# A change to a kernel

A Trainium2 kernel in Tile. Each change is traced through the code before it is run; then its result is given, and at the end why.

## The inputs

From the reference program:

~~~python
D_MODEL = 1024
BATCH = 1
SEQ = 2048
DEPTH = 1
D_MIX = D_MODEL
RWKV_WIDTH = D_MIX // 2
RWKV_HEAD_DIM = 64
RWKV_HEADS = RWKV_WIDTH // RWKV_HEAD_DIM
DECAY_LORA = 64
ICLR_LORA = 64
GATE_LORA = 128
GLA_V_WIDTH = D_MIX - RWKV_WIDTH
GLA_HEADS = 4
GLA_DV = GLA_V_WIDTH // GLA_HEADS
GLA_DK = GLA_DV // 2
GLA_K_WIDTH = GLA_HEADS * GLA_DK
GLA_GATE_LORA = 16
GLA_TAU = 16.0
GLA_CHUNK = 16
N_GROUPS = 4
EXPERTS_PER_GROUP = 8
N_EXPERTS = N_GROUPS * EXPERTS_PER_GROUP
TOP_K = 2
D_EXPERT = 512
MOE_BLOCK = 128
RMS_EPS = 1e-6
RWKV_GN_EPS = 64e-5
RWKV_SPLITS = (RWKV_WIDTH, RWKV_WIDTH, RWKV_WIDTH, DECAY_LORA, DECAY_LORA, ICLR_LORA, ICLR_LORA, GATE_LORA)
GLA_SPLITS = (GLA_K_WIDTH, GLA_K_WIDTH, GLA_V_WIDTH, GLA_GATE_LORA, GLA_GATE_LORA, GLA_V_WIDTH)
RWKV_COLS = sum(RWKV_SPLITS)
D_IN_PROJ = RWKV_COLS + sum(GLA_SPLITS)
kernel_name = 'bidir_hybrid_rwkv7_gla_hmoe'
~~~

The reference program's inputs, by name, type and shape:

~~~text
x: float32 [1, 2048, 1024]
ln1_w: float32 [1, 1024]
w_in: float32 [1, 1024, 3488]
rw_mu: float32 [1, 1920]
rw_w0_f: float32 [1, 512]
rw_w2_f: float32 [1, 64, 512]
rw_w0_b: float32 [1, 512]
rw_w2_b: float32 [1, 64, 512]
rw_a0_f: float32 [1, 512]
rw_a2_f: float32 [1, 64, 512]
rw_a0_b: float32 [1, 512]
rw_a2_b: float32 [1, 64, 512]
rw_g2: float32 [1, 128, 512]
rw_k_k: float32 [1, 512]
rw_k_a: float32 [1, 512]
rw_r_k: float32 [1, 8, 64]
rw_ln_w: float32 [1, 512]
rw_ln_b: float32 [1, 512]
gla_gw2_f: float32 [1, 16, 256]
gla_gb_f: float32 [1, 256]
gla_gw2_b: float32 [1, 16, 256]
gla_gb_b: float32 [1, 256]
gla_norm_w: float32 [1, 512]
w_out: float32 [1, 1024, 1024]
ln2_w: float32 [1, 1024]
moe_w_coarse: float32 [1, 1024, 4]
moe_b_coarse: float32 [1, 4]
moe_w_fine: float32 [1, 1024, 32]
moe_b_fine: float32 [1, 32]
moe_w_gate: float32 [1, 32, 1024, 512]
moe_w_up: float32 [1, 32, 1024, 512]
moe_w_down: float32 [1, 32, 512, 1024]
ln_f_w: float32 [1024]
~~~

## The kernel

This version passes the check below. Parts that the changes do not touch are left out, as marked.

~~~python
# ... lines 1 to 5 stand in the diff
from concourse._compat import with_exitstack
from concourse.masks import make_identity
F32 = mybir.dt.float32
F16 = mybir.dt.float16
F32R = mybir.dt.float32r
I32 = mybir.dt.int32
AF = mybir.ActivationFunctionType
ALU = mybir.AluOpType
AX = mybir.AxisListType
PSUM = bass.MemoryType.PSUM
DRAM = bass.MemoryType.DRAM
T = 2048
D = 1024
NT = T // 128
CH = 64
NCH = T // CH
NP = 4
# ... lines 23 to 26 left out
VECS = [("rw_mu", 15), ("rw_w0_f", 4), ("rw_w0_b", 4), ("rw_a0_f", 4),
        ("rw_a0_b", 4), ("rw_k_k", 4), ("rw_k_a", 4), ("rw_r_k", 4), ("rw_ln_w", 4),
        ("rw_ln_b", 4), ("gla_gb_f", 2), ("gla_gb_b", 2), ("gla_norm_w", 4), ("ln2_w", 8)]
NV = sum(n for _, n in VECS)
VOFF = {}
_o = 0
for _n, _c in VECS:
    VOFF[_n] = _o
    _o += _c
@with_exitstack
def tile_kernel(ctx, tc, I, out, dbg=None, stop=99):
    nc = tc.nc
# ... lines 39 to 45 stand in the diff
    sVT = dram.tile([NT, 128, 512], F32, name="sVT")
    sY = dram.tile([NT, 128, NP, 128], F32, name="sY")
    sW = dram.tile([NP, 2, 2, 64, 1024], F32, name="sW")
    sQ = dram.tile([NP, 2, 2, 64, 1024], F32, name="sQ")
    sLT = dram.tile([8, 128, 4, 256], F16, name="sLT")
    sGQ = dram.tile([NT, 128, 4, 256], F32, name="sGQ")
    sGV = dram.tile([NT, 128, 512], F32, name="sGV")
    sGL = dram.tile([64, T], F32, name="sGL")
    sGM = dram.tile([128, 4, NT, 2], F32, name="sGM")
    sOG = dram.tile([NT, 128, 4, 128], F32, name="sOG")
    sGO = dram.tile([NT, 128, 512], F32, name="sGO")
    sX2 = dram.tile([NT, 128, D], F32, name="sX2")
    sH = dram.tile([T, 2 * D], F16, name="sH")
    sT = dram.tile([2048 + 128, 32], I32, name="sT")
    sYb = dram.tile([2 * T, D], F32, name="sYb")
# ... lines 61 to 67 left out
    fdec = const.tile([128, 2, NP, NCH + 1], F32, name="fdec")
    vec = const.tile([128, NV], F32, name="vec")
    oms = const.tile([128, 15], F32, name="oms")
    kks = const.tile([128, NP], F32, name="kks")
    hm = const.tile([128, 15], F32, name="hm")
    hw0 = const.tile([128, 2, NP], F32, name="hw0")
    ha0 = const.tile([128, 2, NP], F32, name="ha0")
    hka = const.tile([128, NP], F32, name="hka")
    oka = const.tile([128, NP], F32, name="oka")
# ... lines 77 to 83 left out
        V.tensor_scalar(v, ss, scale, eps, op0=ALU.mult, op1=ALU.add)
        S.activation(y, v, AF.Sqrt)
        V.reciprocal(y, y)
        V.scalar_tensor_tensor(u, y, v, y, op0=ALU.mult, op1=ALU.mult)
        V.tensor_scalar(u, u, -0.5, 1.5, op0=ALU.mult, op1=ALU.add)
        V.tensor_tensor(y, y, u, op=ALU.mult)
        return y
    pool = lambda name, bufs=1, **kw: tc.tile_pool(name=name, bufs=bufs, reuse_waits="tile", **kw)
    p4, pxs = ExitStack(), ExitStack()
# ... lines 93 to 97 left out
    def split(wh, wl, src):
        S.activation(wh, src, AF.Copy, scale=SW)
        V.scalar_tensor_tensor(wl, src, SW, wh, op0=ALU.mult, op1=ALU.subtract)
    def weights(c0, wh, wl, n=128):
        for q in range(2):
            wr = wp.tile([128, 512], F32, name="wr", bufs=3).rearrange("p (k c) -> p k c", c=128)
            nc.sync.dma_start(wr[:, :, :n], I["w_in"][0, q * 512:(q + 1) * 512, c0:c0 + n].rearrange("(k p) c -> p k c", p=128))
            split(wh[:, 4 * q:4 * q + 4, 0:n], wl[:, 4 * q:4 * q + 4, 0:n], wr[:, :, :n])
    wsh = wp.tile([128, 4, 8, 128], F16, name="wsh", bufs=1)
    wsl = wp.tile([128, 4, 8, 128], F16, name="wsl", bufs=1)
    place = iter(range(1 << 20))
    def halves(c0):
        i = next(place) % 4
        weights(c0, wsh[:, i], wsl[:, i])
        return wsh[:, i], wsl[:, i]
    def block(wt, j):
        ps = pp.tile([128, 512], F32, name="ip")
        o = slice(j * 512, (j + 1) * 512)
# ... lines 116 to 121 left out
    def pull(gen, n=1):
        for _ in range(n):
            if next(gen, 0) == 0:
                return True
    pr = ExitStack()
# ... lines 127 to 130 left out
    def stream(cts, fin):
        wts = [halves(ct * 128) for ct in cts]
        old = None
        for j in range(5):
            pf, qt = [], []
            for i in range(3):
                if j < 4:
                    p = lo.tile([128, 514], F32, name=f"pf{i}", bufs=2)
                    q = pch.tile([128, 512], F32, name=f"ch{i}")
                    ps = yield from block(wts[i], j)
                    S.activation(p[:, 1:513], ps, AF.Copy, scale=IS2)
                    S.activation(q, ps, AF.Identity, scale=oms[:, cts[i]:cts[i] + 1])
                    if j == 0:
                        G.memset(p[:, 0:1], 0.0)
                    else:
                        G.tensor_copy(p[:, 0:1], old[0][i][:, 512:513])
                    pf.append(p)
                    qt.append(q)
                if j > 0:
                    po, qo = old[0][i], old[1][i]
                    if j < 4:
                        G.tensor_copy(po[:, 513:514], pf[i][:, 1:2])
                    else:
                        G.memset(po[:, 513:514], 0.0)
                    s = sb.tile([128, 512], F32, name="s")
                    G.tensor_tensor(s, po[:, 0:512], po[:, 2:514], op=ALU.add)
# ... lines 157 to 166 left out
    for d, sg in ((0, 1), (1, -1)):
        for hf in range(2):
            rr = slice(64 * hf, 64 * hf + 64)
            for q, base in ((0, -1), (1, 0)):
                G.affine_select(out=mG[d][rr, 64 * q:64 * q + 64], in_=rmask[rr, 0:64], pattern=[[sg, 64]],
                                compare_op=ALU.is_ge, fill=0.0, base=base, channel_multiplier=-sg)
    rm0 = rmask.rearrange("p (c t) -> p c t", t=CH)[:, :, 0:1]
# ... lines 174 to 177 left out
    def low(j, tiles):
        for i, z in enumerate(tiles[0:2]):
# ... lines 180 to 182 left out
            S.activation(hl[:, 0], z, AF.Copy, scale=LSC)
# ... lines 184 to 189 left out
        S.activation(z, z, AF.Tanh, scale=0.5)
        V.tensor_scalar(z, z, 0.5, 0.5, op0=ALU.mult, op1=ALU.add)
        for pi in range(NP):
# ... lines 193 to 195 left out
            S.activation(gs, ps, AF.Copy)
            nc.sync.dma_start(sBG[j * 4:(j + 1) * 4, :, 0, pi, :].rearrange("c p t -> p c t"),
                              gs.rearrange("p (c t) -> p c t", t=128))
    with pool("p0", 2) as p0:
# ... lines 200 to 202 left out
        def x_load(t):
            xts[t] = p0.tile([128, D], F32, name="xt", bufs=NX)
# ... lines 205 to 207 left out
        l1b = p0.tile([128, D], F32, name="l1b", bufs=1)
# ... lines 209 to 211 left out
        for t in range(NT):
# ... lines 213 to 215 left out
            sq = p0.tile([128, D], F32, name="sq", bufs=1)
# ... lines 217 to 220 left out
            o = slice(t * 128, (t + 1) * 128)
            for hf in range(2):
                pt = pm.tile([128, 512], F32, name=f"gr{hf}")
                for k in range(4):
                    c = (hf * 4 + k) * 128
                    P.transpose(pt[:, k * 128:(k + 1) * 128], xt[:, c:c + 128], idf)
                split(xh[:, hf * 4:hf * 4 + 4, o], xl[:, hf * 4:hf * 4 + 4, o], pt.rearrange("p (k t) -> p k t", t=128))
            if t == TV + 1:
                nc.scalar.dma_start(g2, I["rw_g2"][0])
            if t == TL:
                for i, nme in enumerate(("rw_w2_f", "rw_w2_b", "rw_a2_f", "rw_a2_b")):
# ... lines 232 to 234 left out
                    S.activation(lwh[:, i], t_, AF.Copy, scale=SW)
                    V.scalar_tensor_tensor(lwl[:, i], t_[0:64], SW, lwh[0:64, i], op0=ALU.mult, op1=ALU.subtract)
            if t == TV:
                rows = p0.tile([NV, 128], F32, name="vrows", bufs=1)
# ... lines 239 to 246 left out
                V.tensor_scalar(kks, VS("rw_k_k", NP), 256.0, None, op0=ALU.mult)
# ... lines 248 to 256 left out
        for _ in L0:
            pass
    psa = ExitStack()
    sa = psa.enter_context(pool("sa", 2))
    def scan_ops(d, pi, bi, r, k, kk, lt):
        o = slice((bi % 2) * 256, (bi % 2) * 256 + 256)
        cs = slice(pi * 128, (pi + 1) * 128)
        c4 = slice(4 * bi, 4 * bi + 4)
# ... lines 265 to 272 left out
        V.tensor_scalar(L, L, 0.5, 0.5, op0=ALU.mult, op1=ALU.add)
        V.tensor_tensor_scan(L, rmask, L, 0.0, op0=ALU.mult, op1=ALU.add)
        EP = sb.tile([128, 4, CH + 1], F32, name="EP")
        EM = sb.tile([128, 4, CH + 1], F32, name="EM")
        sp = lambda z: z.rearrange("p (c t) -> p c t", t=CH)
        for E, sc in ((EP, -KAP), (EM, KAP)):
            G.memset(E[:, :, 0:1], 1.0)
            S.activation(E[:, :, 1:CH + 1], sp(L), AF.Exp, scale=sc)
        V.tensor_copy(fdec[:, d, pi, bi * 4 + 1:bi * 4 + 5], EP[:, :, CH])
        kd = sb.tile([128, 256], F32, name="kd", bufs=4)
        V.tensor_scalar(kd, ta, hka[:, pi:pi + 1], oka[:, pi:pi + 1], op0=ALU.mult, op1=ALU.add)
        G.tensor_tensor(kd, kd, k[:, o], op=ALU.mult)
        O = sb.tile([128, 4, 4, CH], F32, name="O")
        lo_, hi_ = slice(0, CH), slice(1, CH + 1)
        if d == 0:
            ib, ik, ea, er, eb = 0, 1, EP[:, :, lo_], EP[:, :, hi_], EM[:, :, hi_]
        else:
            ib, ik, ea, er, eb = 1, 0, EM[:, :, hi_], EM[:, :, lo_], EP[:, :, lo_]
        V.scalar_tensor_tensor(O[:, :, ib, :], sp(ta), 1.0, sp(kk[:, o]), op0=ALU.add, op1=ALU.mult)
        V.tensor_tensor(O[:, :, ib, :], O[:, :, ib, :], eb, op=ALU.mult)
# ... lines 293 to 299 stand in the diff
        gt = sa.tile([128, 4, 2, 128], F32, name="gt")
        for hh in range(2):
            rr = slice(64 * hh, 64 * hh + 64)
            pg_ = pm.tile([128, 4, 128], F32, name=f"gr{hh}")
            for c in range(4):
                P.matmul(pg_[:, c, :], O[rr, c, 0:2, :], O[rr, c, 2:4, :], start=True, stop=True)
            V.tensor_tensor(gt[:, :, hh, :], pg_, mG[d][:, None, :].to_broadcast([128, 4, 128]), op=ALU.mult)
        h2 = slice(2 * pi, 2 * pi + 2)
        nc.sync.dma_start(sG[d][c4, :, h2, :].rearrange("c p h t -> p c (h t)"), gt.rearrange("p c h t -> p c (h t)"))
        for bk in range(2):
            r0 = 64 * d + 32 * bk
            nc.sync.dma_start(sW[pi, d, bk, bi * 8:bi * 8 + 8, :].rearrange("b (i j) -> i b j", j=32),
# ... lines 312 to 317 left out
        G.tensor_tensor(bks, O[:, :, 0:2, :].rearrange("p c a t -> p c (a t)"),
                        fdec[:, d, pi, f0:f0 + 4].unsqueeze(2).to_broadcast([128, 4, 128]), op=ALU.mult)
        return bks
    def tokmajor(d, pi, bi, bks):
        c4 = slice(4 * bi, 4 * bi + 4)
# ... lines 323 to 325 left out
        bt = sa.tile([128, 4, 128], F32, name="bt")
        S.activation(bt, pt, AF.Copy)
        nc.sync.dma_start(sBT[d][c4, :, pi, :].rearrange("c p x -> p c x"), bt)
    def inverse(d, pi, go):
        wb = sa.tile([128, 32, 32], F32, name="wb", bufs=1)
        nc.sync.dma_start(wb, sW[pi, d].rearrange("k b (i j) -> (k b) i j", j=32))
        yield
        qb = sa.tile([128, 32, 32], F32, name="qb", bufs=1)
        G.memset(qb, 0.0)
        G.memset(qb.rearrange("p a b -> p (a b)")[:, 0:1024:33], 1.0)
        tb = sa.tile([128, 16 * 16], F32, name="tb", bufs=1)
        if d == 0:
            steps = [(u, slice(0, u), slice(u, 32)) for u in range(31, 0, -1)]
        else:
            steps = [(u, slice(u + 1, 32), slice(0, u + 1)) for u in range(31)]
        for u, ra, ca in steps:
            m, n = ra.stop - ra.start, ca.stop - ca.start
            t_ = tb[:, 0:m * n].rearrange("p (a b) -> p a b", b=n)
            V.tensor_tensor(t_, wb[:, ra, u:u + 1].to_broadcast([128, m, n]), qb[:, u:u + 1, ca].to_broadcast([128, m, n]), op=ALU.mult)
# ... lines 345 to 347 left out
        S.activation(wb.rearrange("p j i -> p i j"), qb, AF.Copy)
# ... lines 349 to 351 left out
        dst = sG[d][:, 64 * d:64 * d + 64, 2 * pi:2 * pi + 2, 0:64]
        for bk in range(2):
            for hh in range(2):
                nc.sync.dma_start(dst[:, 32 * bk:32 * bk + 32, hh, 32 * bk:32 * bk + 32],
                                  qb[64 * bk + hh:64 * bk + 64:2])
        qq = []
        for i in range(2):
            z = sa.tile([128, 16, 32], F32, name=f"q{i}", bufs=1)
            for q in range(4):
                nc.sync.dma_start(z[32 * q:32 * q + 32], sQ[pi, d, i, 16 * q:16 * q + 16].rearrange("b (i j) -> i b j", j=32))
            qq.append(z)
# ... lines 363 to 365 left out
        for i in range(2):
            yield
            ps = pm.tile([128, 16, 32], F32, name="ms")
            for b in range(16):
                for q in range(4):
                    rr = slice(32 * q, 32 * q + 32)
                    P.matmul(ps[rr, b, :], src[0][rr, b, :], src[1][rr, b, :], start=True, stop=True)
            z = sa.tile([128, 16, 32], F32, name="zo", bufs=1)
            S.activation(z, ps, AF.Copy)
            src = (z, qq[1])
        for q in range(4):
            for hh in range(2):
                nc.sync.dma_start(
                    dst[8 * q:8 * q + 8, 32 * d:32 * d + 32, hh, 32 - 32 * d:64 - 32 * d].rearrange("c i j -> i c j"),
                    src[0][32 * q:32 * q + 32].rearrange("i (c h) j -> i c h j", h=2)[:, :, hh, :])
    G.memset(fdec[:, :, :, 0:1], 1.0)
    ready = {}
    def operands(pi):
        def fin(j, tiles):
# ... lines 385 to 399 left out
            S.activation(vt, ps, AF.Copy)
            nc.scalar.dma_start(sVT[j * 4:j * 4 + 4, :, pi * 128:(pi + 1) * 128].rearrange("t p c -> p t c"),
# ... lines 402 to 404 left out
    def gate(h):
        wt = halves(1920 + 1056 + h * 128)
        for j in range(4):
            ps = yield from block(wt, j)
# ... lines 409 to 415 left out
    def decay_low():
        wc = wsh[:, next(place) % 4]
        weights(1920 + 1024, wc[:, :, 0:32], wc[:, :, 32:64], 32)
        for j in range(4):
            ps = pp.tile([128, 512], F32, name="ip")
            o = slice(j * 512, (j + 1) * 512)
            for k in range(8):
                P.matmul(ps[0:64], wc[:, k, 0:64], xh[:, k, o], start=(k == 0), stop=False, skip_group_check=True)
            yield
            for k in range(8):
                P.matmul(ps[0:32], wc[:, k, 0:32], xl[:, k, o], start=False, stop=(k == 7), skip_group_check=True)
# ... lines 427 to 430 left out
    def streams():
        for pi in range(NP):
            yield from operands(pi)
        yield from decay_low()
        for h in range(4):
            yield from gate(h)
# ... lines 437 to 442 left out
    units = [(pi, bi, d) for pi in range(NP) for bi in range(8) for d in range(2)]
    st = {}
    def first(pi, bi, d):
        if d == 0:
            st["lt"] = sb.tile([128, 4, 256], F16, name="lt")
            nc.scalar.dma_start(st["lt"], sLT[bi])
            st["kd"] = []
        k, r, v, kk = ready[pi, bi // 2]
        O, kd = scan_ops(d, pi, bi, r, k, kk, st["lt"])
        st["kd"].append(kd)
        return O
    def bonus(pi, bi, kds):
        k, r, v, kk = ready[pi, bi // 2]
        o = slice((bi % 2) * 256, (bi % 2) * 256 + 256)
        kf, kb = kds
        G.tensor_tensor(kf, kf, kb, op=ALU.add)
# ... lines 459 to 464 left out
    O = first(*units[0])
    for u, (pi, bi, d) in enumerate(units):
        if bi == 0 and d == 0:
            gos.append([sa.tile([128, 16, 32], F32, name=f"go{z}") for z in range(2)])
        kds = st["kd"]
        if u + 1 < len(units):
            On = first(*units[u + 1])
        pull(A)
        bks = gram(d, pi, bi, O, gos[pi][d])
# ... lines 474 to 480 left out
        O = On
# ... lines 482 to 487 left out
    pge = ExitStack()
# ... lines 489 to 500 left out
    def decays(j, pd):
        c4 = slice(4 * j, 4 * j + 4)
        gl = ge.tile([64, 512], F32, name="gl")
        nc.sync.dma_start(gl, sGL[:, j * 512:(j + 1) * 512])
        A_ = ge.tile([128, 4, 512], F32, name="A", bufs=2)
        B_ = ge.tile([128, 4, 512], F32, name="B", bufs=2)
        dec[j] = A_, B_
        gmx = ge.tile([128, 4, 4, 2], F32, name="gmx", bufs=2)
# ... lines 509 to 515 left out
        S.activation(A_, A_, AF.Exp, scale=-1.0)
        yield
        S.activation(A_, A_, AF.Ln, bias=1.0)
        yield
        for i, (tl, d) in enumerate(un):
# ... lines 521 to 527 left out
            else:
                V.tensor_scalar(gmx[:, i, :, 1], a3[:, :, 127], -1.0, None, op0=ALU.mult)
                G.tensor_tensor(b, b, a, op=ALU.subtract)
                src = b3
            V.tensor_copy(gmx[:, i, :, 0], src[:, :, 63])
            V.tensor_tensor(b3, src, gmx[:, i, :, 0:1].to_broadcast([128, 4, 128]), op=ALU.subtract)
            for hh in range(2):
                nc.sync.dma_start(sGM[64 * d:64 * d + 64, 2 * tl + hh, c4], gmx[64 * hh:64 * hh + 64, i])
# ... lines 536 to 541 left out
    for _ in A:
        pull(nxt)
    for _ in nxt:
        pass
    pr.close()
    CAP = 160
    HTB = 1
    NSLOT = 2048 + 128
    wcol = const.tile([128, NT, 2], F32, name="wcol")
    ovl = const.tile([1, 3, 64], I32, name="ovl")
    bcast = lambda a, n: bass.AP(tensor=a.tensor, offset=a.offset, ap=[[0, 128], [1, n]])
    cq = ctx.enter_context(pool("cq", 3))
    p3 = ExitStack()
    c1 = p3.enter_context(pool("c1"))
    cy = p3.enter_context(pool("cy", 2))
    cl = p3.enter_context(pool("cl", 2))
    cw = p3.enter_context(pool("cw", 2))
# ... lines 559 to 590 stand in the diff
                cur["l"] = cy.tile([128, 2, NP, 128], F32, name="yl")
                for d in range(2):
# ... lines 593 to 652 stand in the diff
                V.tensor_tensor(o, z, cur["l"][:, d, 2 * hf:2 * hf + 2, col(d)], op=ALU.add)
            else:
                S.activation(o, z, AF.Copy)
        yield
        if s % 2 == 1 and not second:
            for d in range(2):
                nc.sync.dma_start(sY[chunk(d, s) // 2], yt[:, d])
    def post(s, yt):
        bg = cx.tile([128, 2, 2, NP * 128], F32, name="bg")
        for d in range(2):
            nc.scalar.dma_start(bg[:, d], sBG[chunk(d, s) // 2].rearrange("p a q t -> p a (q t)"))
        y2 = yt.rearrange("p d q t -> p d (q t)")
        sq = cx.tile([128, 2, 512], F32, name="sq")
        for d in range(2):
            pm = ps2.tile([128, 512], F32, name="ms")
            P.matmul(pm, bones, y2[:, d], start=True, stop=True)
            yield
            V.scalar_tensor_tensor(y2[:, d], pm, -1.0 / 64, y2[:, d], op0=ALU.mult, op1=ALU.add)
            S.activation(sq[:, d], y2[:, d], AF.Square)
            pv = ps2.tile([128, 512], F32, name="ms")
# ... lines 673 to 677 left out
        S.activation(sq, sq, AF.Exp, scale=-0.5)
        yield
        V.tensor_tensor(y2, y2, sq, op=ALU.mult)
        for pi in range(NP):
            V.tensor_scalar(yt[:, :, pi, :], yt[:, :, pi, :], VC("rw_ln_w", pi), VC("rw_ln_b", pi), op0=ALU.mult, op1=ALU.add)
        yield
        for d in range(2):
            G.tensor_tensor(y2[:, d], y2[:, d], bg[:, d, 1], op=ALU.add)
            V.tensor_tensor(y2[:, d], y2[:, d], bg[:, d, 0], op=ALU.mult)
            todo.append((chunk(d, s) // 2, yt[:, d]))
            yield
    pgb, pgl = ExitStack(), ExitStack()
    f, b = slice(0, 64), slice(64, 128)
    gla = {}
    def gla_in():
# ... lines 693 to 695 left out
        def v_part(t):
            o = slice(t * 128, (t + 1) * 128)
# ... lines 698 to 703 left out
            vs = wp.tile([128, 512], F32, name="wr", bufs=3)
            S.activation(vs, ps, AF.Copy, scale=IS2)
# ... lines 706 to 710 left out
        for t in range(VH):
            yield from v_part(t)
            yield
        wts = [halves(1920 + 256 * ai + 128 * tl) for tl, ai in cols]
        def products(j):
            c4 = slice(4 * j, 4 * j + 4)
            for n, (tl, ai) in enumerate(cols):
                ps = yield from block(wts[n], j)
                for d in range(2):
                    qs = wp.tile([128, 512], F32, name="wr", bufs=3)
                    V.scalar_tensor_tensor(qs, ps, IS2 * (1.0 if ai else 0.125), dec[j][ai][:, 2 * tl + d], op0=ALU.mult, op1=ALU.mult)
                    for hh in range(2):
                        nc.sync.dma_start(
                            sGQ[c4, 64 * d:64 * d + 64, 2 * tl + hh, ai * 128:ai * 128 + 128].rearrange("c p t -> p c t"),
                            qs[64 * hh:64 * hh + 64, :].rearrange("p (c t) -> p c t", t=128))
# ... lines 726 to 728 left out
        for j in range(4):
            nxt = decays(j + 1, ps2) if j < 3 else iter(())
            for _ in products(j):
                pull(nxt)
                yield
            for _ in nxt:
                yield
        pge.close()
        z = next(place) % 4
        assert z == 0
        gb = pgb.enter_context(pool("gb"))
        pgu = ExitStack()
# ... lines 741 to 747 left out
        lo_, hi_ = slice(0, NT - 1), slice(1, NT)
        V.memset(gf, 0.0)
        V.tensor_tensor(gf[f, lo_], gmid[f, hi_], gmid[f, lo_], op=ALU.subtract)
        V.tensor_tensor(gf[f, lo_], gf[f, lo_], gend[f, lo_], op=ALU.add)
        V.tensor_tensor(gf[b, hi_], gmid[b, lo_], gmid[b, hi_], op=ALU.subtract)
        V.tensor_tensor(gf[b, hi_], gf[b, hi_], gend[b, lo_], op=ALU.subtract)
        S.activation(gf, gf, AF.Exp, scale=1.0 / 16)
        V.memset(St[f, 0], 0.0)
        V.memset(St[b, NT - 1], 0.0)
        def keys(t):
# ... lines 758 to 760 left out
            pk = ps2.tile([128, 4, 128], F32, name="ms")
# ... lines 762 to 766 left out
        def forward(t):
            V.tensor_tensor(St[f, t + 1], St[f, t + 1], St[f, t], op=ALU.add)
            V.tensor_tensor(St[f, t + 1], St[f, t + 1], gf[f, t].unsqueeze(2).to_broadcast([64, 4, 128]), op=ALU.mult)
        def parts(t, kr, vs):
            pu = ps2.tile([128, 4, 128], F32, name="ms")
            for h in range(4):
                P.matmul(pu[:, h, :], kr[:, h, :], vs[:, h * 128:(h + 1) * 128], start=True, stop=True)
            if t < NT - 1:
                V.tensor_copy(St[f, t + 1], pu[f])
            if t > 0:
                S.activation(St[b, t - 1], pu[b], AF.Copy)
        done, t = 0, VH
        for z in SEQ:
            if z:
                kr = yield from keys(t)
                vs = yield from v_part(t)
# ... lines 783 to 796 left out
    def gla_out():
# ... lines 798 to 801 left out
        mF = gw.tile([128, 128], F32, name="mF", bufs=1)
        mB = gw.tile([128, 128], F32, name="mB", bufs=1)
        G.affine_select(out=mF, in_=ones, pattern=[[1, 128]], compare_op=ALU.is_ge, fill=0.0, base=0, channel_multiplier=-1)
        G.affine_select(out=mB, in_=ones, pattern=[[-1, 128]], compare_op=ALU.is_ge, fill=0.0, base=0, channel_multiplier=1)
        St, gf = gla["St"], gla["gf"]
        gl2 = {}
        def load(c):
            qk = gw.tile([128, 4, 256], F32, name="qk", bufs=3)
            nc.sync.dma_start(qk, sGQ[c])
            vt = gw.tile([128, 4, 128], F32, name="vf", bufs=3)
            nc.scalar.dma_start(vt, sGV[c].rearrange("p (h v) -> p h v", v=128))
            gl2[c] = qk, vt
        def scores(c):
            if c < NT - 1:
                V.tensor_tensor(St[b, c], St[b, c], St[b, c + 1], op=ALU.add)
                V.tensor_tensor(St[b, c], St[b, c], gf[b, c + 1].unsqueeze(2).to_broadcast([64, 4, 128]), op=ALU.mult)
# ... lines 818 to 826 left out
            ab = gw.tile([128, 4, 128], F32, name="w1", bufs=1)
            V.tensor_tensor(at, pf, mF[:, None, :].to_broadcast([128, 4, 128]), op=ALU.mult)
            V.tensor_tensor(ab, pb, mB[:, None, :].to_broadcast([128, 4, 128]), op=ALU.mult)
            V.tensor_tensor(at, at, ab, op=ALU.add)
            gl2[c] = qk, vt, at
        def mixed(c):
# ... lines 833 to 835 left out
            po = ps2.tile([128, 4, 128], F32, name="ms")
# ... lines 837 to 842 left out
            S.activation(gl2["o"][:, c % 2], po2, AF.Copy)
            gl2[c] = gl2["o"], sq
        def normed(c):
            o2, sq = gl2.pop(c)
            if c % 2 == 1:
                gl2["r"] = gw.tile([128, 2, 512], F32, name="r2", bufs=1)
            r2 = gl2["r"]
            pv = ps2.tile([128, 512], F32, name="ms")
# ... lines 851 to 876 left out
    F, W = [gla_in()], []
    for s in range(NCH // 2 + 2):
        for _ in chain(s):
            for _ in range(FP["gla" in cur]):
                pull_all(F)
            pull_all(W)
            if F or "gla" in cur:
                continue
            cur["gla"] = 1
# ... lines 886 to 890 left out
            G.memset(emp, 4 * T)
            nc.sync.dma_start(sT.rearrange("(p a) e -> p a e", p=128), emp[:, None, :].to_broadcast([128, NSLOT // 128, 32]))
            def out_weights():
                for k in range(8):
                    wr = q1.tile([128, D], F32, name="wor", bufs=2)
# ... lines 896 to 909 left out
            G.iota(io32, pattern=[[1, 32]], base=0, channel_multiplier=0, allow_small_or_imprecise_dtypes=True)
            idt = q1.tile([128, NT, 2], I32, name="idt")
            G.iota(idt, pattern=[[128, NT], [T, 2]], base=0, channel_multiplier=1)
# ... lines 913 to 915 left out
            G.affine_select(out=trih, in_=oneh, pattern=[[1, 128]], compare_op=ALU.is_ge, fill=0.0, base=-1, channel_multiplier=-1)
            V.memset(cnt, 0.0)
            F.append(gla_out())
            W.append(out_weights())
    while F or W:
        pull_all(F)
        pull_all(W)
    pgl.close()
    pgb.close()
    cx = p3.enter_context(pool("cx"))
    qs = p4.enter_context(pool("qs", 2, space=PSUM, side="right"))
    q2 = p4.enter_context(pool("q2", 2, side="right"))
    qr = p4.enter_context(pool("qr", 2, side="right"))
# ... lines 929 to 935 stand in the diff
        nc.sync.dma_start(dbg["sMX"], sGO.rearrange("c p (h t) -> c p h t", h=4))
        p3.close()
        pp2.close()
        return
    def first_max(src, mx, io, n, w, g):
        eq = qr.tile([128, GR4, 8], F32, name="eq")[:, 0:g, 0:n]
        V.tensor_tensor(eq, src, mx.unsqueeze(2).to_broadcast([128, g, n]), op=ALU.is_lt)
        V.scalar_tensor_tensor(eq, eq, 64.0, io[:, None, 0:n].to_broadcast([128, g, n]), op0=ALU.mult, op1=ALU.add)
        ix = qr.tile([128, GR4], F32, name=f"ix{w}")[:, 0:g]
        V.tensor_reduce(ix, eq, axis=AX.X, op=ALU.min)
        oh = qr.tile([128, GR4, 8], F32, name=f"oh{w}")[:, 0:g, 0:n]
        V.tensor_tensor(oh, io[:, None, 0:n].to_broadcast([128, g, n]), ix.unsqueeze(2).to_broadcast([128, g, n]), op=ALU.is_equal)
        return oh, ix
    def route(t0, lg, g):
        bc = lambda z, n: z.unsqueeze(2).to_broadcast([128, g, n])
        c, f = lg[:, :, 0:4], lg[:, :, 4:36]
        cm = qr.tile([128, GR4], F32, name="cm")[:, 0:g]
        V.tensor_reduce(cm, c, axis=AX.X, op=ALU.max)
        ec = qr.tile([128, GR4, 4], F32, name="ec")[:, 0:g]
        V.tensor_tensor(ec, c, bc(cm, 4), op=ALU.subtract)
        S.activation(ec, ec, AF.Exp)
        pg = qr.tile([128, GR4], F32, name="pg")[:, 0:g]
        V.tensor_reduce(pg, ec, axis=AX.X, op=ALU.add)
# ... lines 959 to 961 left out
        for j in range(g):
            V.tensor_tensor(fs4[:, j], f[:, j].rearrange("p (g e) -> p e g", e=8),
                            og[:, j][:, None, :].to_broadcast([128, 8, 4]), op=ALU.mult)
        fs = qr.tile([128, GR4, 8], F32, name="fs")[:, 0:g]
        V.tensor_reduce(fs, fs4, axis=AX.X, op=ALU.add)
        m1 = qr.tile([128, GR4], F32, name="m1")[:, 0:g]
        m2 = qr.tile([128, GR4], F32, name="m2")[:, 0:g]
        V.tensor_reduce(m1, fs, axis=AX.X, op=ALU.max)
        o1, i1 = first_max(fs, m1, io32, 8, 1, g)
        V.scalar_tensor_tensor(fs, o1, -3.0e38, fs, op0=ALU.mult, op1=ALU.add)
        V.tensor_reduce(m2, fs, axis=AX.X, op=ALU.max)
        o2, i2 = first_max(fs, m2, io32, 8, 2, g)
        yield
        V.tensor_tensor(m2, m2, m1, op=ALU.subtract)
        S.activation(m2, m2, AF.Exp)
        V.scalar_tensor_tensor(pg, m2, 1.0, pg, op0=ALU.add, op1=ALU.mult)
# ... lines 978 to 980 left out
        for ix in (i1, i2):
            V.scalar_tensor_tensor(ix, gi, 8.0, ix, op0=ALU.mult, op1=ALU.add)
            o = qr.tile([128, GR4, 32], F16, name=f"OH{len(oh)}")[:, 0:g]
            V.tensor_tensor(o, io32[:, None, :].to_broadcast([128, g, 32]), bc(ix, 32), op=ALU.is_equal)
            oh.append(o)
        ob = qr.tile([128, GR4, 32], F16, name="ob")[:, 0:g]
        V.tensor_tensor(ob, oh[0], oh[1], op=ALU.add)
# ... lines 988 to 996 left out
        for k, ix in enumerate((i1, i2)):
            tp = qr.tile([128, GR4, 32], F32, name="tp")[:, 0:g]
            V.tensor_tensor(tp, ps_, oh[k], op=ALU.mult)
            px = qr.tile([128, GR4], F32, name="px")[:, 0:g]
            V.tensor_reduce(px, tp, axis=AX.X, op=ALU.add)
            V.scalar_tensor_tensor(px, px, 32.0, ix, op0=ALU.mult, op1=ALU.add)
            pi_ = qr.tile([128, GR4], I32, name=f"pi{k}")[:, 0:g]
            V.tensor_copy(pi_, px)
            places.append(pi_)
        yield
        for k, pi_ in enumerate(places):
            for j in range(g):
                ins = G.indirect_dma_start(out=sTf, out_offset=bass.IndirectOffsetOnAxis(ap=pi_[:, j:j + 1], axis=0),
                                           in_=idt[:, order[t0 + j], k:k + 1], in_offset=None)
                for o in scat:
# ... lines 1012 to 1021 stand in the diff
        order.append(t)
        gx = q2.tile([128, 4, 128], F32, name="gx", bufs=3)
        nc.sync.dma_start(gx, sGO[t].rearrange("p (h t) -> p h t", t=128))
        xt = q2.tile([128, D], F32, name="xo", bufs=3)
        nc.scalar.dma_start(xt, I["x"][0, t * 128:(t + 1) * 128, :])
        mh = q2.tile([128, 8, 128], F16, name="mh", bufs=3)
        ml = q2.tile([128, 8, 128], F16, name="ml", bufs=3)
        for z, o in ((gx, slice(4, 8)), (yr, slice(0, 4))):
            S.activation(mh[:, o], z, AF.Copy, scale=LSC)
            V.scalar_tensor_tensor(ml[:, o], z, LSC, mh[:, o], op0=ALU.mult, op1=ALU.subtract)
        ks = list(range(4, 8)) + list(range(4))
        for n in range(2):
# ... lines 1034 to 1039 left out
        cur["st"].append(nc.sync.dma_start(sX2[t], xt).ins)
        hT = q2.tile([128, 8, 128], F32, name="hT", bufs=HTB)
        for hf in range(2):
            pt = ps2.tile([128, 4, 128], F32, name="ms")
            for k in range(4):
                P.transpose(pt[:, k, :], xt[:, (hf * 4 + k) * 128:(hf * 4 + k + 1) * 128], idf)
            S.activation(hT[:, hf * 4:hf * 4 + 4, :], pt, AF.Copy)
        h2 = q2.tile([128, D], F32, name="h2")
        ss = q2.tile([128, 1], F32, name="ss")
        S.activation(h2, xt, AF.Square, accum_out=ss)
# ... lines 1050 to 1054 left out
        gi = next(i for i, z in enumerate(ends) if pos < z)
        t0 = ends[gi] - GRP[gi]
        if pos == t0:
            cur["lg"] = qr.tile([128, GR4, 36], F32, name="lg")
        V.scalar_tensor_tensor(cur["lg"][:, pos - t0, :], pl_, rs, brt, op0=ALU.mult, op1=ALU.add)
        if pos == ends[gi] - 1:
            routes.append(route(t0, cur["lg"][:, 0:GRP[gi]], GRP[gi]))
        V.scalar_tensor_tensor(h2, xt, rs, l2b, op0=ALU.mult, op1=ALU.mult)
        hh = q2.tile([128, 2, D], F16, name="hh")
        S.activation(hh[:, 0], h2, AF.Copy, scale=SW)
        V.scalar_tensor_tensor(hh[:, 1], h2, SW, hh[:, 0], op0=ALU.mult, op1=ALU.subtract)
        nc.sync.dma_start(sH[t * 128:(t + 1) * 128, :], hh.rearrange("p a d -> p (a d)"))
    def tiles():
        while len(order) < NT:
            if todo:
                yield from outproj(*todo.pop(0))
            yield
    cur["st"] = []
    todo, posts, routes, B = [], [post(NCH // 2 + 1, cur["y"])], [], tiles()
    for s in range(NCH // 2 + 2, NCH):
        cur["s"] = s
        for _ in chain(s):
# ... lines 1077 to 1079 left out
        if s % 2:
            posts.append(post(s, cur["y"]))
    cur["s"], cur["st"] = NCH, []
# ... lines 1083 to 1085 left out
    p5, p6 = ExitStack(), ExitStack()
    m1_ = p5.enter_context(pool("m1"))
    mp = {"wq": p6.enter_context(pool("wq", 4)), "wsp": [p6.enter_context(pool("wsp", 6))] * 6}
    wpl = iter(range(1 << 20))
    def weights_of(e, res, dyn=False):
        for i, (nme, kt) in enumerate((("moe_w_gate", 4), ("moe_w_up", 4), ("moe_w_down", 2))):
            src = I[nme][0, e] if not dyn else I[nme][0, bass.ds(e, 1)].rearrange("o k f -> (o k) f")
            for c in range(2):
# ... lines 1094 to 1096 left out
                whl = mp["wsp"][next(wpl) % len(mp["wsp"])].tile([128, 2, 2048], F16, name="whl")
                wh, wl = whl[:, 0], whl[:, 1]
                for q in range(2):
                    o = slice(1024 * q, 1024 * q + 1024)
                    split(wh[:, o], wl[:, o], wr[:, o])
                    yield
                res.append(tuple(z.rearrange("p (k f) -> p k f", k=kt) for z in (wh, wl)))
    wts = []
    W = weights_of(0, wts)
    while not pull(B):
        pull_all(routes)
        if len(order) >= WT and cur["st"]:
            with tc.issue_after(cur["st"].pop()):
# ... lines 1110 to 1112 left out
    for _ in W:
# ... lines 1114 to 1122 left out
    if True:
# ... lines 1124 to 1140 left out
        for n in range(4):
            G.memset(qtr[32 * n:32 * n + 32, :], n)
        idq = m1_.tile([128, 32], I32, name="idq")
        V.tensor_scalar(idq, idr, 4, None, op0=ALU.mult)
        V.tensor_tensor(idq, idq, qtr.to_broadcast([128, 32]), op=ALU.add)
# ... lines 1146 to 1148 left out
        def scatter(dst, ix, src, bound):
            ins = G.indirect_dma_start(out=dst, out_offset=bass.IndirectOffsetOnAxis(ap=ix, axis=0), in_=src, in_offset=None,
# ... lines 1151 to 1162 left out
        def expert(wts, xs, sc, sc2=None):
# ... lines 1164 to 1166 left out
            for a in range(2):
                for kq in range(2):
# ... lines 1169 to 1175 left out
                    ins = S.activation(o, pt[:, :, 0:nt], AF.Copy) if a == 0 else V.tensor_copy(o, pt[:, :, 0:nt])
# ... lines 1177 to 1193 left out
                last["V"] = V.tensor_tensor(al[:, m, 0:nt], sg[:, 0:nt], ah[:, m, 0:nt], op=ALU.subtract).ins
                yield
            ym = cq.tile([128, 2, NP, 128], F32, name="yt").rearrange("p d q t -> p (d q t)")
# ... lines 1197 to 1207 left out
                    last["V"] = V.tensor_scalar(ym[:, 512:1024], pd, dn, None, op0=ALU.mult).ins
# ... lines 1209 to 1247 left out
        last = {}
        PL = (0, 1, 2, 2, 2, 2, 1, 1, 2)
        xs = gather(tkm[:, 0:1], tkr[:, 0:1])
        for e in range(32):
            nxt, W = [], iter(())
            xe = xs
            if e < 31:
                xs, W = gather(tkm[:, e + 1:e + 2], tkr[:, e + 1:e + 2]), weights_of(e + 1, nxt)
# ... lines 1256 to 1267 left out
        for t in range(0, NT, 2):
            xr.append(fx.tile([128, 2, D], F32, name=f"xr{t}"))
            load = nc.sync.dma_start(xr[-1], sX2[t:t + 2].rearrange("t p d -> p t d"))
        with ExitStack() as p7:
# ... lines 1272 to 1275 left out
            with tc.For_i(0, nbr, 1) as iv:
                er = nc.values_load(ovl[0:1, 0, bass.ds(iv, 1)], min_val=0, max_val=31)
                br = nc.values_load(ovl[0:1, 1, bass.ds(iv, 1)], min_val=0, max_val=NSLOT - 128)
# ... lines 1279 to 1288 left out
        def summed(t):
            yt = f2.tile([128, 2, D], F32, name="yf", bufs=6)
# ... lines 1291 to 1314 left out
def kernel(**inputs):
# ... lines 1316 to 1327 left out
    for i, (shape, dtype) in enumerate(_OUTS):
        dt = _mybir.dt.from_np(_np.dtype(dtype))
        outs.append(nc.dram_tensor(f"out_{i}_dram", shape, dt, kind="ExternalOutput").ap())
# ... lines 1331 to 1334 left out
~~~

## The check

Each version is built for the chip and then run in the instruction-level simulator with its race detector on. The run must end, and the outputs must be finite and agree with the reference within bounds. A version can fail by a data race, a semaphore race, a deadlock, NaN or inf, wrong values, a read of memory that it has not written, or a refusal by the build. The simulator fills memory that was never written with NaN and refuses most reads of bytes that still belong to an earlier tile. Tile gives a tile its slot at its first write; tiles of one tag take their slots in the order in which the code first writes them, while other ready work may be reordered; a deadlock over slots is found when the kernel is built.

## Change 1, to the kernel above

~~~diff
--- before.py
+++ after.py
@@ -1,5 +1,5 @@
 import math
-from contextlib import ExitStack
+from contextlib import ExitStack, nullcontext
 import concourse.bass as bass
 import concourse.tile as tile
 from concourse import mybir
@@ -39,7 +39,7 @@
     V, S, G, P = nc.vector, nc.scalar, nc.gpsimd, nc.tensor
     dram = ctx.enter_context(tc.tile_pool(name="dram", bufs=1, space=DRAM))
     const = ctx.enter_context(tc.tile_pool(name="const", bufs=1))
-    sAR = [dram.tile([NCH, 128, NP, 2 * CH], F32, name=f"sAR{d}") for d in range(2)]
+    sAR = [dram.tile([NCH, 64, 8, 2 * CH], F32, name=f"sAR{d}") for d in range(2)]
     sG = [dram.tile([NCH, 128, 8, 2 * CH], F32, name=f"sG{d}") for d in range(2)]
     sBT = [dram.tile([NCH, 128, NP, 128], F32, name=f"sBT{d}") for d in range(2)]
     sBG = dram.tile([NT, 128, 2, NP, 128], F32, name="sBG")
@@ -293,7 +293,9 @@
         V.scalar_tensor_tensor(O[:, :, 2, :], sp(kk[:, o]), -0.5, ea, op0=ALU.mult, op1=ALU.mult)
         G.tensor_tensor(O[:, :, ik, :], sp(kd), eb, op=ALU.mult)
         V.tensor_tensor(O[:, :, 3, :], sp(r[:, o]), er, op=ALU.mult)
-        nc.sync.dma_start(sAR[d][c4, :, pi, :].rearrange("c p x -> p c x"), O[:, :, 2:4, :].rearrange("p c a t -> p c (a t)"))
+        for hh in range(2):
+            nc.sync.dma_start(sAR[d][c4, :, 2 * pi + hh, :].rearrange("c p x -> p c x"),
+                              O[64 * hh:64 * hh + 64, :, 2:4, :].rearrange("p c a t -> p c (a t)"))
         return O, kd
     def gram(d, pi, bi, O, go):
         c4 = slice(4 * bi, 4 * bi + 4)
@@ -559,32 +561,44 @@
     pp2 = ExitStack()
     ps2 = pp2.enter_context(pool("ps2", 2, space=PSUM))
     chunk = lambda d, s: s if d == 0 else NCH - 1 - s
-    N = [[c1.tile([128, 2, 2, 2, 64], F32, name=f"N{hf}{i}") for i in range(2)] for hf in range(2)]
-    for hf in range(2):
-        for i in range(2):
-            G.memset(N[hf][i], 0.0)
+    fd = c1.tile([128, 8, NCH + 1], F32, name="fd")
+    for d in range(2):
+        for hh in range(2):
+            nc.sync.dma_start(fd[64 * d:64 * d + 64, hh::2, :], fdec[64 * hh:64 * hh + 64, d])
     fcol = lambda d, s: s + 1 if d == 0 else NCH - 1 - s
+    BR = [slice(64 * d, 64 * d + 64) for d in range(2)]
+    OR = BR[::-1]
     cur = {}
+    def vload(s):
+        res = []
+        for d in range(2):
+            c = chunk(d, s)
+            z = cl.tile([128, 8, 64], F32, name=f"uv{d}")
+            (nc.sync if d else nc.scalar).dma_start(
+                z[OR[d]], sVT[c // 2, 64 * (c % 2):64 * (c % 2) + 64, :].rearrange("t (h v) -> t h v", v=64))
+            res.append(z)
+        return res
+    cur["uv"] = vload(0)
+    for d in range(2):
+        G.memset(cur["uv"][d][BR[d]], 0.0)
     def chain(s):
         last, second = s == NCH - 1, s >= NCH // 2
-        ar, gr, bt, uv = [], [], [], []
+        ar, bt, uv = [], [], cur["uv"]
+        tb = cl.tile([128, 8, 128], F32, name="tb")
         for d in range(2):
             c = chunk(d, s)
             eng = nc.sync if d else nc.scalar
-            z = cl.tile([128, NP, 128], F32, name=f"ar{d}")
-            eng.dma_start(z, sAR[d][c])
+            z = cl.tile([128, 8, 128], F32, name=f"ar{d}")
+            eng.dma_start(z[BR[d]], sAR[d][c])
+            eng.dma_start(z[OR[d]], sG[d][c, OR[d]])
             ar.append(z)
-            z = cl.tile([128, 8, 128], F32, name=f"gr{d}")
-            eng.dma_start(z, sG[d][c])
-            gr.append(z)
+            eng.dma_start(tb[BR[d]], sG[d][c, BR[d]])
             if not last:
                 z = cl.tile([128, 8, 64], F32, name=f"bt{d}")
                 eng.dma_start(z, sBT[d][c].rearrange("p q (h k) -> p (q h) k", h=2))
                 bt.append(z)
-            z = cl.tile([128, 8, 64], F32, name=f"uv{d}")
-            G.memset(z[64 * d:64 * d + 64], 0.0)
-            eng.dma_start(z[64 - 64 * d:128 - 64 * d], sVT[c // 2, 64 * (c % 2):64 * (c % 2) + 64, :].rearrange("t (h v) -> t h v", v=64))
-            uv.append(z)
+        if not last:
+            cur["uv"] = vload(s + 1)
         if s % 2 == 0:
             cur["y"] = cq.tile([128, 2, NP, 128], F32, name="yt")
             if second:
@@ -593,60 +607,56 @@
                     nc.scalar.dma_start(cur["l"][:, d], sY[chunk(d, s) // 2])
         yt = cur["y"]
         col = lambda d: slice(64 * (chunk(d, s) % 2), 64 * (chunk(d, s) % 2) + 64)
-        bank = lambda: [ps2.tile([128, 4, 64], F32, name="xu", bufs=4) for _ in range(2)]
+        bank = lambda n="xu": [ps2.tile([128, 4, 64], F32, name=n) for _ in range(2)]
         HD = [(hf, d) for hf in range(2) for d in range(2)]
         px = bank()
         for i in range(4):
-            for st in range(2):
-                for hf, d in HD:
-                    h, o = 4 * hf + i, px[hf][64 * d:64 * d + 64, i, :]
-                    if st == 0:
-                        P.matmul(o, ar[d][:, h // 2, 0:64], N[hf][s % 2][:, d, i // 2, i % 2, :], start=True, stop=False)
-                    else:
-                        P.matmul(o, gr[d][:, h, 0:64], uv[d][:, h, :], start=False, stop=True)
+            for hf, d in HD:
+                h = 4 * hf + i
+                P.matmul(px[hf][BR[d], i, :], ar[d][:, h, 0:64], uv[d][:, h, :], start=True, stop=True)
         xs = cw.tile([128, 8, 64], F32, name="xs")
         S.activation(xs[:, 0:4], px[0], AF.Copy)
         V.tensor_copy(xs[:, 4:8], px[1])
+        py = bank("yo")
+        first = {}
+        def yhalf(st):
+            for d in range(2):
+                for h2 in range(2):
+                    for hf in range(2):
+                        for hh in range(2):
+                            h, o = 4 * hf + 2 * h2 + hh, py[hf][64 * hh:64 * hh + 64, 2 * d + h2, :]
+                            if st == 0:
+                                with tc.issue_after(first[hf, hh]) if (hf, hh) in first else nullcontext():
+                                    m = P.matmul(o, uv[d][:, h, :], ar[d][:, h, 64:128], start=(hf, hh) not in first, stop=False,
+                                                 skip_group_check=True)
+                                first.setdefault((hf, hh), m.ins)
+                            else:
+                                P.matmul(o, uv[d][BR[d], h, :], tb[BR[d], h, 64:128], start=False, stop=True, skip_group_check=True)
+        yhalf(0)
+        if not last:
+            for d in range(2):
+                G.tensor_tensor(cur["uv"][d][BR[d]], uv[d][BR[d]], fd[BR[d], :, fcol(d, s)].unsqueeze(2).to_broadcast([64, 8, 64]), op=ALU.mult)
         yield
         pu = bank()
         for i in range(4):
             for hf, d in HD:
-                br, h = slice(64 * d, 64 * d + 64), 4 * hf + i
-                P.matmul(pu[hf][br, i, :], gr[d][br, h, 0:64], xs[br, h, :], start=True, stop=True)
+                h = 4 * hf + i
+                P.matmul(pu[hf][BR[d], i, :], tb[BR[d], h, 0:64], xs[BR[d], h, :], start=True, stop=True)
         for hf in range(2):
-            S.activation(uv[0][0:64, 4 * hf:4 * hf + 4, :], pu[hf][0:64], AF.Copy)
-            V.tensor_copy(uv[1][64:128, 4 * hf:4 * hf + 4, :], pu[hf][64:128])
-        if not last:
-            tn = cw.tile([128, 2, 2, 2, 64], F32, name="tn")
-            for hf, d in HD:
-                for hh in range(2):
-                    rr = slice(64 * hh, 64 * hh + 64)
-                    G.tensor_tensor(tn[rr, hf, d], N[hf][s % 2][rr, d, :, hh, :],
-                                    fdec[rr, d, 2 * hf:2 * hf + 2, fcol(d, s)].unsqueeze(2).to_broadcast([64, 2, 64]), op=ALU.mult)
+            S.activation(uv[0][BR[0], 4 * hf:4 * hf + 4, :], pu[hf][BR[0]], AF.Copy)
+            V.tensor_copy(uv[1][BR[1], 4 * hf:4 * hf + 4, :], pu[hf][BR[1]])
         yield
         if not last:
             pn = bank()
             for i in range(4):
                 for hf, d in HD:
-                    h, rr = 4 * hf + i, slice(64 * (i % 2), 64 * (i % 2) + 64)
-                    P.matmul(pn[hf][rr, 2 * d + i // 2, :], bt[d][:, h, :], uv[d][:, h, :], start=True, stop=True)
-            for hf in range(2):
-                for hh in range(2):
-                    rr = slice(64 * hh, 64 * hh + 64)
-                    V.tensor_tensor(N[hf][(s + 1) % 2][rr, :, :, hh, :], tn[rr, hf],
-                                    pn[hf][rr].rearrange("p (d q) v -> p d q v", d=2), op=ALU.add)
-            yield
-        py = bank()
-        for d in range(2):
-            for h2 in range(2):
-                for st in range(2):
-                    for hf in range(2):
-                        for hh in range(2):
-                            h, o = 4 * hf + 2 * h2 + hh, py[hf][64 * hh:64 * hh + 64, 2 * d + h2, :]
-                            if st == 0:
-                                P.matmul(o, N[hf][s % 2][:, d, h2, hh, :], ar[d][:, h // 2, 64:128], start=True, stop=False)
-                            else:
-                                P.matmul(o, uv[d][:, h, :], gr[d][:, h, 64:128], start=False, stop=True)
+                    h = 4 * hf + i
+                    P.matmul(pn[hf][BR[d], i, :], bt[d][:, h, :], uv[d][:, h, :], start=True, stop=True)
+            for hf, d in HD:
+                o = cur["uv"][d][BR[d], 4 * hf:4 * hf + 4, :]
+                V.tensor_tensor(o, o, pn[hf][BR[d]], op=ALU.add)
+            yield
+        yhalf(1)
         for hf, d in HD:
             o, z = yt[:, d, 2 * hf:2 * hf + 2, col(d)], py[hf][:, 2 * d:2 * d + 2]
             if second:
@@ -929,7 +939,7 @@
     sTf = sT.rearrange("s (e o) -> (s e) o", o=1)
     scat = []
     WT = 10
-    GRP = (4, 4, 4, 3, 1)
+    GRP = (4, 4, 4, 2, 2)
     GR4 = max(GRP)
     ends = [sum(GRP[:i + 1]) for i in range(len(GRP))]
     if stop <= 2:
@@ -1012,10 +1022,11 @@
                     tc.declare_no_dep(ins.ins, o.ins, reason="places of different tokens")
                 scat.append(ins)
                 yield
+    spl = iter(range(1 << 20))
     def small(n):
         if cur["s"] < NCH:
             return ps2.tile([128, 512], F32, name="ms")[:, 0:n]
-        return ps2.tile([128, 4, 64], F32, name="xu", bufs=4).rearrange("p a b -> p (a b)")[:, 0:n]
+        return ps2.tile([128, 4, 64], F32, name=("xu", "yo")[next(spl) % 2]).rearrange("p a b -> p (a b)")[:, 0:n]
     order = []
     def outproj(t, yr):
         pos = len(order)
~~~

### Trace

1. Hunks in order.
 - Import: `nullcontext` is added.
 - `sAR[d]`: [NCH,128,NP,128] becomes [NCH,64,8,128], with head as its own axis.
 - `scan_ops`: one store of `O[:, :, 2:4, :]` becomes two, one per 64-partition half.
 - Chain setup: the `N` tiles go, `fd` is new, and `vload` with the `uv` state comes in.
 - `chain`: `gr` goes; `ar` holds A/R plus the k rows of `sG`; `tb` holds the b rows. Tag "xu" falls to the pool's 2 slots, tag "yo" has 2. `yhalf` splits the output product.
 - `GRP` becomes (4,4,4,2,2). `small` alternates "xu" and "yo".

2. `sAR` layout. `sAR[d][c4, :, 2 * pi + hh, :]` viewed as "c p x -> p c x" is [64,4,128]. The source `O[64*hh:64*hh+64, :, 2:4, :]` merged over (a t) is also [64,4,128]. Head 2pi+hh had its features on partitions 64hh of pair pi, so each element goes to its own head. The halves pi=0,hh=0 (head 0) through pi=3,hh=1 (head 7) fill all 8 heads, and bi=0..7 fills all 32 chunks. The load `z[BR[d]]` from `sAR[d][c]` is [64,8,128] on both sides.

3. Which gram rows go where? For d=0, `ib, ik = 0, 1`: b rows are 0-63 and k rows 64-127. `BR[0]`=0-63 and `OR[0]`=64-127, so `ar[0]` gets k rows and `tb` gets b rows. For d=1, ib=1: b rows are 64-127 = `BR[1]`, k rows 0-63 = `OR[1]`. The inverse is stored through `sG[d][:, 64 * d:64 * d + 64, ..., 0:64]`, on the b rows, hence read from `tb[BR[d], h, 0:64]`. The two DMAs into `tb` cover both halves, and those into each `ar[d]` cover all 128 partitions. No unwritten byte reaches a matmul.

4. `fd`: `fd[64*d:64*d+64, hh::2, :]` is [64,4,33], from `fdec[64*hh:64*hh+64, d]`, also [64,4,33]. Index hh+2pi matches the head order. Column 0 of `fdec` is memset to 1, and `bi * 4 + 1:bi * 4 + 5` writes columns 1 to 32. The four DMAs cover all of `fd`. `fcol` is unchanged: s=0 gives columns 1 and 31; s=30 gives 31 and 1.

5. State by hand. s=0: `vload(0)` puts V on `OR[d]`, and memset puts zeros on `BR[d]`. px is K=128: A·N plus Gk·V, the same sum that the old two matmuls formed, whose b rows met zeros. yhalf(0) gives R·N plus Gk·V with N still in place.
 Then the G multiply reads N from `uv[d][BR[d]]` into the next tile's `BR[d]`. Only after that in the code do S and V overwrite `uv[0][BR[0]]` and `uv[1][BR[1]]` with U. Is that a write-after-read hazard? The readers are written earlier on the same bytes, so Tile makes the writers wait for them.
 pn takes `bt[d]` (K=128) against U and V, and adds into the next tile: decayed N plus the update, as `tn`+`pn` did. At s=15 the steps are the same. At s=31 `not last` skips `vload`, the decay and pn; yhalf(1) still reads U.

6. Slots of `uv`: `vload(s+1)` in chain(s) takes the slot of uv(s-1), whose last reader is yhalf(1) of chain(s-1), written before. At most two are live with bufs 2. No later instruction has to run before an earlier one to free a slot.

7. PSUM slots. px, pu and pn each take both "xu" slots; px is evacuated to `xs` before pu, pu into `uv` before pn, pn by V before the next px. py takes both "yo" slots and is freed by the evacuation at the end of the chain. yhalf(0) of s+1 waits on that. With "ms" at 2, the total is 6 banks, as with the earlier 4+2. In `small`, the requests alternate over two tags of two slots each, four slots in all as before. Its callers' bodies are partly left out.

8. Written bits in `py`. Key (hf,hh): bank hf, partitions 64hh..64hh+63, i.e. two quadrants. The first matmul, d=0,h2=0, has start=True and clears the bits of those quadrants over the bank. The other three have start=False, find clear bits and overwrite, provided they come later. Could the scheduler put one ahead? `tc.issue_after(first[hf, hh])` forbids it, and PE matmuls run in order. yhalf(1) adds to the same addresses, so it follows its own st=0 write. The PSUM page's rule that one `first_mm` serves several groups with disjoint columns is met: columns 2d+h2 differ.

9. Row tiles. yhalf(1) uses K=64: `uv[d][BR[d], h, :]` sits on rows 64d, output on partitions 64hh of bank hf. So d=0 and d=1 write the same bank × quadrants from different row tiles. The Trainium skill says such writes collide if simultaneous, and queue order by itself is not enough. Can they be simultaneous? In order, d=0 ends h2=1: (hf0,hh0), (hf0,hh1), (hf1,hh0), (hf1,hh1); then d=1 begins (hf0,hh0). The last bank-0, hh=0 write of row tile 0 is followed by (hf1,hh0), which uses the same array tile and so streams behind it. The matmul of d=1 starts after that one, since matmuls start and complete in order. Thus bank 0 has moved on before row tile 64 reaches it; the same holds for hh=1 and bank 1.
 Could scheduling interleave them? pn is traced before yhalf(1) and needs both U halves, so the operands of yhalf(1) are generally ready together. No explicit edge fixes the order of the matmuls into bank 0 against those into bank 1, though, so some risk stays.

10. Operand rules. V's add reads `o` (SBUF, start 64d) and `pn` (PSUM, start 64d): one PSUM input. G touches SBUF only. `m.ins` follows the use of `.ins` on other instructions. SBUF: `N` (8192 B) and `tn` leave, `fd` (1056 B) enters; `ar` plus `tb` is 16384+8192, equal to the old `ar`+`gr`. The sum shrinks.

11. `GRP` sums to 16; ends are 4,8,12,14,16. GR4 stays 4. Position 12 opens a group closed at 13, and 14 one closed at 15. Every token is routed once.

12. Yields: after xs, after pu, after pn and after the evacuation, as before, so the interleaving with `F` and `B` keeps its count.

13. Weighing: arithmetic, coverage and slots close. The riskiest new access is yhalf(1), two row tiles into one PSUM bank and quadrant, closed by the d-outer, hf/hh-inner order that puts a same-tile matmul to the other bank between them. No failure certain on every schedule was found; a bank conflict (B) is the main alternative. The forecast is a pass.

Verdict before the run: it passes the check (chance of passing: 66 in 100).

### Result

The version failed with a data race.

~~~text
PsumBankConflict: PSUM bank conflict (core 0): PE WRITE(yo_9940) and the earlier PE WRITE(yo_9940) both use PSUM bank 2, partitions 0-31, and nothing orders them: the earlier instruction is PE instruction #6992 and engine PE is only synchronized with PE instructions through #6957. PSUM collision: two Tensor Engine matmuls from different row tiles (stationary operands at SBUF partitions 0 and 64, tiling mode 64x64) write the same PSUM bank quadrant (partitions 0-63 and 0-63) without ordering. The PE array runs different row tiles of one tiling mode concurrently; on trn2 this is NRT error 1004 (PSUM_COLLISION) at 4 or more fp32 columns per matmul and silently wrong sums at 1-2 columns.
Prior Instruction I-10092 :  PE Matmult out=[dt.float32@yo_9940_set+64:[[256, 64], [1, 64]]] in=[dt.float32@tb_9902_set+320:[[1024, 64], [1, 64]], dt.float32@uv0_9648_set+128:[[512, 64], [1, 64]]] start_tensor_calc=False stop_tensor_calc=True tile_size=(64, 64) tile_position=(0, 0) 
Current Instruction I-10096 :  PE Matmult out=[dt.float32@yo_9940_set+128:[[256, 64], [1, 64]]] in=[dt.float32@tb_9902_set+65600:[[1024, 64], [1, 64]], dt.float32@uv1_9650_set+32768:[[512, 64], [1, 64]]] start_tensor_calc=False stop_tensor_calc=True tile_size=(64, 64) tile_position=(64, 0) 
~~~

## Trying a fix

Step 9 saw this conflict but wrongly took the order of issue as closing it. The prior matmul I-10092 writes `yo` at +64 from `tb` +320: d=0, h2=1, head 2, row tile 0. The current one, I-10096, writes +128 from `tb` +65600: d=1, h2=0, head 0, row tile 64. Both are `py[0]`, PSUM bank 2, partitions 0-63. The K=64 line of `yhalf(1)` set it off, since `py[hf]` holds both directions. The matmuls issued between them add no ordering; PE is synchronized only through #6957, before #6992. A repair can keep row tiles out of each other's bank and quadrant. Indexing `py` by d, with columns 2hf+h2, does so with the same two slots; waits or K=128 with padded rows would need more work.

~~~diff
--- before.py
+++ after.py
@@ -625,10 +625,10 @@
                     for hf in range(2):
                         for hh in range(2):
-                            h, o = 4 * hf + 2 * h2 + hh, py[hf][64 * hh:64 * hh + 64, 2 * d + h2, :]
+                            h, o = 4 * hf + 2 * h2 + hh, py[d][64 * hh:64 * hh + 64, 2 * hf + h2, :]
                             if st == 0:
-                                with tc.issue_after(first[hf, hh]) if (hf, hh) in first else nullcontext():
-                                    m = P.matmul(o, uv[d][:, h, :], ar[d][:, h, 64:128], start=(hf, hh) not in first, stop=False,
+                                with tc.issue_after(first[d, hh]) if (d, hh) in first else nullcontext():
+                                    m = P.matmul(o, uv[d][:, h, :], ar[d][:, h, 64:128], start=(d, hh) not in first, stop=False,
                                                  skip_group_check=True)
-                                first.setdefault((hf, hh), m.ins)
+                                first.setdefault((d, hh), m.ins)
                             else:
                                 P.matmul(o, uv[d][BR[d], h, :], tb[BR[d], h, 64:128], start=False, stop=True, skip_group_check=True)
@@ -659,5 +659,5 @@
         yhalf(1)
         for hf, d in HD:
-            o, z = yt[:, d, 2 * hf:2 * hf + 2, col(d)], py[hf][:, 2 * d:2 * d + 2]
+            o, z = yt[:, d, 2 * hf:2 * hf + 2, col(d)], py[d][:, 2 * hf:2 * hf + 2]
             if second:
                 V.tensor_tensor(o, z, cur["l"][:, d, 2 * hf:2 * hf + 2, col(d)], op=ALU.add)
~~~

Bank d now receives K=64 products only from row tile 64d, so the reported pair falls into different banks. Each (d,hh) has one start=True, and `issue_after` holds the other three first writes behind it. Evacuation reads columns 2hf to 2hf+1, the same pair order as `yt`. Slot counts and sizes stay. `pu` uses disjoint quadrants. The remaining risk is a fault later in the run, in left-out callers of `small` or in the values, that this stop hid. Chance of passing: 85 in 100.

The patched version passed the check.

The run confirms that no `yo` conflict is left and that the values agree; a chip did not run it. The patch cures the fault: in `yhalf(1)` row tile 0 writes only `py[0]` and row tile 64 only `py[1]`. It adds no wait and gives up no part of the change. The new key of `first` was not tested alone. No printed line needs the same mend: `pu` already separates the row tiles by quadrant.

## Why change 1 failed

The deciding rule is on the PSUM page of the Trainium skill and in the message: different row tiles must not write one bank and quadrant at the same time, and it is up to software to order them. Disjoint columns do not help. The page gives measured collisions of this kind on trn2, so the hazard is real; whether these two matmuls overlap on a chip was not run. Before the change the output matmuls spanned all 128 rows.

The trace in hindsight. Step 9 found the exact place, bank and row tiles, then closed it with "Thus bank 0 has moved on before row tile 64 reaches it". It took in-order matmuls, with another bank's matmul between, for an ordering of the writes from two row tiles. The TensorE page of the Trainium skill shows matmuls of different row tiles running concurrently, starting about 4 ns apart.

The step's "the same holds for hh=1 and bank 1" also fails on its own terms for bank 1. After the last (hf1,hh0) or (hf1,hh1) write of d=0, no other matmul uses that array tile before row tile 64 writes bank 1. Nothing in the printed code makes the d=1 matmuls of `yhalf(1)` wait for the completion of the d=0 ones, and Tile gives two matmuls into one PSUM bank queue order only; that absence should have ended the step at B.

Step 13 then called the fault merely an alternative, and its closing rested on the same timing argument. Step 8, on the written bits, holds. So does the finding of step 9 on `pu`: row tile d writes only partitions `BR[d]`. The patched version carries that separation over to `py`, by bank instead of by quadrant.

To carry over. When a full-height matmul is split to 64 rows, list for each PSUM bank and quadrant the row tiles that write it; two of one tiling mode without a wait or an explicit drain between them are a conflict, whatever their columns or issue order.
